# A change to a kernel

A Trainium2 kernel in Tile. Each change is traced through the code before it is run; then its result is given, and at the end why.

## The inputs

From the reference program:

~~~python
D_MODEL = 1024
BATCH = 1
SEQ = 1024
DEPTH = 2
GRID_W = 64
HEAD_DIM = 64
LRU_BLOCKS = 6
LRU_BLOCK_DIM = 64
LRU_WIDTH = LRU_BLOCKS * LRU_BLOCK_DIM
RET_HEADS = 6
RET_WIDTH = RET_HEADS * HEAD_DIM
NA_HEADS = 4
NA_WIDTH = NA_HEADS * HEAD_DIM
MIX_WIDTH = LRU_WIDTH + RET_WIDTH + NA_WIDTH
IN_WIDTH = 2 * LRU_WIDTH + 4 * RET_WIDTH + 3 * NA_WIDTH
CONV_WIDTH = 4
LRU_C = 8.0
LRU_A_MIN = 0.9
LRU_A_MAX = 0.999
RET_CHUNK = 128
ROPE_BASE = 10000.0
GN_EPS = 1e-6
NA_MAX_KH = 8
NA_KW = 16
NA_QB = 16
NA_KS = NA_QB + NA_KW
D_FF = -(-8 * D_MODEL // (3 * 256)) * 256
DEEPNORM_ALPHA = (2 * DEPTH) ** 0.25
DEEPNORM_BETA = (8 * DEPTH) ** -0.25
LN_EPS = 1e-5
kernel_name = "hybrid_lru_retention_natten_deepnorm_encoder"
_drawn_inputs = setup_inputs
def setup_inputs(seed: int = 0) -> dict:
    key = jax.random.key(seed)
    ks = jax.random.split(key, 20)
    def nrm(k, shape, scale):
        return jax.random.normal(k, shape, jnp.float32) * scale
    x = nrm(ks[0], (BATCH, SEQ, D_MODEL), 1.0)
    w_in = nrm(ks[1], (DEPTH, D_MODEL, IN_WIDTH), D_MODEL ** -0.5)
    conv_w = nrm(ks[2], (DEPTH, CONV_WIDTH, LRU_WIDTH), CONV_WIDTH ** -0.5)
    conv_b = nrm(ks[3], (DEPTH, LRU_WIDTH), 0.01)
    lru_w_a = nrm(ks[4], (DEPTH, 2, LRU_BLOCKS, LRU_BLOCK_DIM, LRU_BLOCK_DIM), LRU_BLOCK_DIM ** -0.5)
    lru_b_a = nrm(ks[5], (DEPTH, 2, LRU_WIDTH), 0.01)
    lru_w_x = nrm(ks[6], (DEPTH, 2, LRU_BLOCKS, LRU_BLOCK_DIM, LRU_BLOCK_DIM), LRU_BLOCK_DIM ** -0.5)
    lru_b_x = nrm(ks[7], (DEPTH, 2, LRU_WIDTH), 0.01)
    a_pow = jax.random.uniform(ks[8], (DEPTH, 2, LRU_WIDTH), jnp.float32, minval=LRU_A_MIN, maxval=LRU_A_MAX)
    a0 = a_pow ** (1.0 / LRU_C)
    lru_lam = jnp.log(a0) - jnp.log1p(-a0)
    ret_gn_w = 1.0 + nrm(ks[9], (DEPTH, RET_WIDTH), 0.02)
    na_rpb = nrm(ks[10], (DEPTH, NA_HEADS, 2 * NA_MAX_KH - 1, 2 * NA_KW - 1), 0.02)
    w_out = nrm(ks[11], (DEPTH, MIX_WIDTH, D_MODEL), MIX_WIDTH ** -0.5 * DEEPNORM_BETA)
    ln1_g = 1.0 + nrm(ks[12], (DEPTH, D_MODEL), 0.02)
    ln1_b = nrm(ks[13], (DEPTH, D_MODEL), 0.01)
    w_gate = nrm(ks[14], (DEPTH, D_MODEL, D_FF), D_MODEL ** -0.5)
    w_up = nrm(ks[15], (DEPTH, D_MODEL, D_FF), D_MODEL ** -0.5)
    w_down = nrm(ks[16], (DEPTH, D_FF, D_MODEL), D_FF ** -0.5 * DEEPNORM_BETA)
    ln2_g = 1.0 + nrm(ks[17], (DEPTH, D_MODEL), 0.02)
    ln2_b = nrm(ks[18], (DEPTH, D_MODEL), 0.01)
    return {'x': x, 'w_in': w_in, 'conv_w': conv_w, 'conv_b': conv_b,
            'lru_w_a': lru_w_a, 'lru_b_a': lru_b_a, 'lru_w_x': lru_w_x, 'lru_b_x': lru_b_x,
            'lru_lam': lru_lam, 'ret_gn_w': ret_gn_w, 'na_rpb': na_rpb, 'w_out': w_out,
            'ln1_g': ln1_g, 'ln1_b': ln1_b, 'w_gate': w_gate, 'w_up': w_up, 'w_down': w_down,
            'ln2_g': ln2_g, 'ln2_b': ln2_b}
def setup_inputs(seed=0):
    import zlib
    import numpy as np
    out = dict(_drawn_inputs(seed))
    spreads = {}
    factors = {'lru_b_a': 64.0,
     'lru_b_x': 64.0,
     'ret_gn_w': 8.0,
     'na_rpb': 64.0,
     'ln1_b': 2.867,
     'ln2_b': 2.851,
     'conv_b': 3.005}
    for name, (base, spread) in spreads.items():
        noise = np.random.default_rng([zlib.crc32(name.encode()), seed]).standard_normal(out[name].shape)
        drawn = base * np.exp(spread * noise) if base else spread * noise
        out[name] = jnp.asarray(drawn.astype(out[name].dtype))
    for name, factor in factors.items():
        out[name] = (out[name] * factor).astype(out[name].dtype)
    return out
~~~

## The kernel

This version passes the check below. Parts that the changes do not touch are left out, as marked.

~~~python
from contextlib import ExitStack
import numpy as np
import concourse.bass as bass
import concourse.tile as tile
from concourse import mybir
from concourse._compat import with_exitstack
F32 = mybir.dt.float32
F32R = mybir.dt.float32r
AF = mybir.ActivationFunctionType
ALU = mybir.AluOpType
PSUM = bass.MemoryType.PSUM
DRAM = bass.MemoryType.DRAM
P = 128
D = 1024
SEQ = 1024
DEPTH = 2
KC = D // P
FC = 22
ALPHA = float((2 * DEPTH) ** 0.25)
LN_EPS = 1e-5
GN_EPS = 1e-6
NEG = -1.0e30
NCOL = 27
S_RQ, S_RK, S_RG, S_NQ, S_NK, S_LX, S_LG = 0, 3, 6, 9, 11, 13, 16
NSTAT = 19
COLS = (0, 8, 24, 32)
TYPES = (0, 1, 1, 2)
OFFS = (0, -8, -16)
GELU_C = float(np.sqrt(2.0 / np.pi))
def weave(*lists):
    todo = [((i + 0.5) / len(st), n, f) for n, st in enumerate(lists) for i, f in enumerate(st)]
    for _, _, f in sorted(todo, key=lambda t: t[:2]):
        f()
class Trunk:
    def __init__(self, ctx, tc, a):
        self.tc, self.nc, self.a = tc, tc.nc, a
        pool = lambda name, bufs, **kw: ctx.enter_context(tc.tile_pool(name=name, bufs=bufs, **kw))
# ... lines 38 to 40 left out
        self.bp = pool("bp", 3)
        self.wp = pool("wp", 4)
        self.sp = pool("sp", 6)
        self.mp = pool("mp", 8)
        self.dp = pool("dp", 1, space=DRAM)
        self.pm = pool("pm", 1, space=PSUM)
        self.n = 0
        self.rush = 400
    def nm(self, s):
        self.n += 1
        return f"{s}_{self.n}"
    def T(self, s, dt=F32, shape=(P, 1024)):
        return self.tp.tile(list(shape), dt, name=self.nm(s), tag="T")
    def X(self, s):
        return self.xp.tile([P, KC, 512], F32R, name=self.nm(s), tag="X")
    def S(self, s):
        return self.sp.tile([P, 512], F32, name=self.nm(s), tag="S")
    def M(self, s, w):
        return self.mp.tile([P, w], F32, name=self.nm(s), tag=f"m{w}")
    def ps(self, s, tag="mm"):
        return self.pm.tile([P, 512], F32, name=self.nm(s), tag=tag, bufs={"mm": 2, "mx": 3, "mo": 1, "ml": 2}[tag])
    def px_(self, s):
        return self.ps(s, "mx")
    def order(self, later, earlier):
        self.tc.add_manual_dep(
            later.ins,
            earlier.ins.name,
            mybir.DependencyInfo(mybir.DependencyClass.NoSync, mybir.DependencyReason.DATA),
            reason="order",
        )
    def mm(self, out, lhsT, rhs, start, stop):
        return self.nc.tensor.matmul(out, lhsT=lhsT, rhs=rhs, start=start, stop=stop)
    def hi(self, out, src, scale=1.0):
        return self.nc.scalar.activation(out, src, AF.Copy, scale=scale)
    def lo(self, out, src, hi, eng=None):
        return (eng or self.nc.vector).tensor_tensor(out=out, in0=src, in1=hi.bitcast(F32), op=ALU.subtract)
    def wload(self, src, n=1024):
        nc = self.nc
        raw = self.wp.tile([P, 1024], F32, name=self.nm("wraw"), tag="wraw", bufs=3)
        nc.sync.dma_start(raw[:, :n], src)
        wh = self.wp.tile([P, 1024], F32R, name=self.nm("wh"), tag="wh")
        wl = self.wp.tile([P, 1024], F32R, name=self.nm("wl"), tag="wl")
        with self.tc.high_priority(offset=self.rush):
            self.hi(wh[:, :n], raw[:, :n])
            self.lo(wl[:, :n], raw[:, :n], wh[:, :n])
        return wh, wl
    def setup(self):
        nc, a = self.nc, self.a
        def const(name, shape, src):
            t = self.cp.tile(shape, F32, name=name, tag=name)
            nc.sync.dma_start(t, src)
            return t
        self.ident = const("ident", [P, P], a["c_ident"])
# ... lines 94 to 98 left out
        self.half = self.cp.tile([P, 8], F32, name="half", tag="half")
        nc.gpsimd.memset(self.half, -0.5)
        self.gneps = self.cp.tile([P, 1], F32, name="gneps", tag="gneps")
        nc.vector.memset(self.gneps, GN_EPS)
        c = self.cols
        z = self.cp.tile([P, DEPTH, 6], F32, name="z", tag="z")
        e = self.cp.tile([P, DEPTH, 6], F32, name="e", tag="e")
        s = self.cp.tile([P, DEPTH, 6], F32, name="s", tag="s")
        s2 = self.cp.tile([P, DEPTH, 6], F32, name="s2", tag="s2")
        w = self.cp.tile([P, DEPTH, 6], F32, name="w", tag="w")
        lam = c[:, :, 18:24]
        V = nc.vector
        V.tensor_scalar(z, lam, -1.0, None, op0=ALU.mult)
        V.tensor_tensor(out=e, in0=lam, in1=z, op=ALU.min)
        nc.scalar.activation(e, e, AF.Exp)
        V.tensor_scalar(w, e, 2.0, None, op0=ALU.add)
        V.reciprocal(w, w)
        V.tensor_tensor(out=s, in0=e, in1=w, op=ALU.mult)
        V.tensor_tensor(out=s2, in0=s, in1=s, op=ALU.mult)
        V.memset(w, 1.0 / 17.0)
        for n in (15, 13, 11, 9, 7, 5, 3, 1):
            V.tensor_tensor(out=w, in0=w, in1=s2, op=ALU.mult)
            V.tensor_scalar(w, w, 1.0 / n, None, op0=ALU.add)
        V.tensor_tensor(out=s, in0=s, in1=w, op=ALU.mult)
        V.tensor_scalar(z, z, 0.0, 4.0, op0=ALU.max, op1=ALU.mult)
        self.c4 = self.cp.tile([P, DEPTH, 6], F32, name="c4", tag="c4")
        self.n4 = self.cp.tile([P, DEPTH, 6], F32, name="n4", tag="n4")
        V.scalar_tensor_tensor(out=self.c4, in0=s, scalar=8.0, in1=z, op0=ALU.mult, op1=ALU.add)
        V.tensor_scalar(self.n4, self.c4, -1.0, None, op0=ALU.mult)
        self.hb = self.cp.tile([P, DEPTH, 12], F32, name="hb", tag="hb")
        V.tensor_scalar(self.hb, c[:, :, 6:18], 0.5, None, op0=ALU.mult)
        self.vd = self.dp.tile([DEPTH, SEQ, 256], F32, name="vd", tag="vd")
        self.yd = self.dp.tile([5, P, SEQ], F32, name="yd", tag="yd")
        self.xd = self.dp.tile([SEQ, D], F32, name="xd", tag="xd")
    def bias(self):
        nc, a = self.nc, self.a
        self.U = self.dp.tile([DEPTH, 4, 16, 3, 480], F32, name="ubias", tag="ubias")
        u = [self.T("u", shape=(P, 2, 480)), self.T("u", shape=(P, 2, 480))]
        for cq in range(16):
            o = 15 - cq
            nc.sync.dma_start(u[0][cq::16, :, :].rearrange("p t (r k) -> p (t r) k", k=32), a["p_rpb"][:, 0:30, o : o + 32])
            nc.sync.dma_start(u[1][cq::16, 0, :].rearrange("p (r k) -> p r k", k=32), a["p_rpb"][:, 30:45, o : o + 32])
        for ty in range(3):
            ut = u[ty // 2][:, ty % 2, :].rearrange("p (r k) -> p r k", k=32)
            nc.gpsimd.tensor_tensor(
                out=ut, in0=ut, in1=self.cmask[:, ty : ty + 1, :].to_broadcast([P, 15, 32]), op=ALU.add
            )
            nc.sync.dma_start(
                self.U.rearrange("l h c t x -> (l h c) t x")[:, ty, :], u[ty // 2][:, ty % 2, :]
            )
    def ret_tables(self, after):
        nc, a = self.nc, self.a
        self.cos, self.sin = self.T("cos"), self.T("sin")
        self.decay, self.qw = self.T("decay", shape=(P, 6, P)), self.T("qw", shape=(P, 3, 2, P))
        for t, n in ((self.cos, "cos"), (self.sin, "sin"), (self.decay, "decay"), (self.qw, "qw")):
            d = nc.sync.dma_start(t, a["c_" + n])
            if after is not None:
                self.order(d, after)
    def load_x(self):
        nc = self.nc
        self.XH = [self.X("xh"), self.X("xh")]
        self.XL = [self.X("xl"), self.X("xl")]
        for hf in range(2):
            for k2 in range(4):
                raw = self.T("xraw", shape=(P, 2, 512))
                nc.scalar.dma_start(raw, self.a["x_t"][:, 2 * k2 : 2 * k2 + 2, hf * 512 : hf * 512 + 512])
                h = self.XH[hf][:, 2 * k2 : 2 * k2 + 2, :]
                self.hi(h, raw)
                self.lo(self.XL[hf][:, 2 * k2 : 2 * k2 + 2, :], raw, h)
    def proj(self, w, s):
        wh, wl = w
        out = []
        for hf in range(2):
            ps = self.ps(s)
            for k in range(KC):
                for i, (w_, x_) in enumerate(((wh, self.XH), (wh, self.XL), (wl, self.XH))):
                    self.mm(ps, w_[:, k * P : (k + 1) * P], x_[hf][:, k, :], k == 0 and i == 0, k == KC - 1 and i == 2)
            out.append(ps)
        return out
    def projw(self, f, s):
        return self.proj(self.wload(self.a["w_st"][self.l, f]), s)
    def proj_nat(self, name, n, per, evac):
        ws = [self.wload(self.a[name][self.l, i], per * n) for i in range(KC // per)]
        for tt in range(8):
            hf, c = tt // 4, (tt % 4) * P
            ps = self.ps(name)
            for k in range(KC):
                wh, wl = ws[k // per]
                o = (k % per) * n
                for i, (x_, w_) in enumerate(((self.XH, wh), (self.XL, wh), (self.XH, wl))):
                    self.mm(ps[:, :n], x_[hf][:, k, c : c + P], w_[:, o : o + n], k == 0 and i == 0, k == KC - 1 and i == 2)
            evac(tt, ps)
    def lru_main(self, c, z):
        A = self.nc.scalar
        def f(s, key):
            def step():
                ps = self.projw(s + c, key)
                z[key] = self.T(key)
                with self.tc.high_priority(offset=self.rush):
                    for hf in range(2):
                        A.activation(z[key][:, hf * 512 : hf * 512 + 512], ps[hf], AF.Copy)
            return step
        return [f(S_LX, "xs"), f(S_LG, "gx")]
    def lru_mix(self, c, z, ys):
        nc, l, V, A = self.nc, self.l, self.nc.vector, self.nc.scalar
        cw = lambda j: self.convw[:, l, c, j : j + 1]
        def conv():
            xs, xc = z["xs"], self.T("xc")
            V.tensor_scalar(xc, xs, cw(2), cw(4), op0=ALU.mult, op1=ALU.add)
            for j, sh in ((0, 2), (1, 1)):
                V.scalar_tensor_tensor(out=xc[:, sh:], in0=xs[:, : SEQ - sh], scalar=cw(j), in1=xc[:, sh:], op0=ALU.mult, op1=ALU.add)
            V.scalar_tensor_tensor(out=xc[:, : SEQ - 1], in0=xs[:, 1:], scalar=cw(3), in1=xc[:, : SEQ - 1], op0=ALU.mult, op1=ALU.add)
            xh, xl = self.T("xch", F32R), self.T("xcl", F32R)
            self.hi(xh, xc)
            self.lo(xl, xc, xh)
            z["xc"], z["xh"], z["xl"] = xc, xh, xl
            z["g"] = self.wload(self.a["w_lru"][l, c], 512)
        def gate(d, g):
            def step():
                gh, gl = z["g"]
                tg = self.T("tg")
                o = (d * 2 + g) * P
                for hf in range(2):
                    ps = self.ps("lg", "ml")
                    sl = slice(hf * 512, hf * 512 + 512)
                    self.mm(ps, gh[:, o : o + P], z["xh"][:, sl], True, False)
                    self.mm(ps, gh[:, o : o + P], z["xl"][:, sl], False, False)
                    self.mm(ps, gl[:, o : o + P], z["xh"][:, sl], False, True)
                    b = g * 6 + d * 3 + c
                    A.activation(tg[:, sl], ps, AF.Tanh, scale=0.5, bias=self.hb[:, l, b : b + 1])
                z["t", d, g] = tg
            return step
        def rates(d):
            def step():
                tr, ti = z["t", d, 0], z["t", d, 1]
                c4 = self.c4[:, l, d * 3 + c : d * 3 + c + 1]
                n4 = self.n4[:, l, d * 3 + c : d * 3 + c + 1]
                at, q = self.T("a"), self.T("q")
                A.activation(at, tr, AF.Exp, scale=n4, bias=n4)
                A.activation(tr, tr, AF.Tanh, scale=c4, bias=c4)
                nc.gpsimd.tensor_tensor(out=q, in0=at, in1=at, op=ALU.mult)
                V.scalar_tensor_tensor(out=q, in0=q, scalar=1.0, in1=tr, op0=ALU.add, op1=ALU.mult)
                V.scalar_tensor_tensor(out=ti, in0=ti, scalar=1.0, in1=z["xc"], op0=ALU.add, op1=ALU.mult)
                z["a", d], z["q", d] = at, q
            return step
        def scan(d):
            def step():
                tr, ti, at, q = z["t", d, 0], z["t", d, 1], z["a", d], z["q", d]
                A.activation(q, q, AF.Sqrt, scale=0.25)
                nc.gpsimd.tensor_tensor(out=q, in0=q, in1=ti, op=ALU.mult)
                if d == 0:
                    V.tensor_tensor_scan(tr, at, q, 0.0, op0=ALU.mult, op1=ALU.add)
                else:
                    V.tensor_tensor_scan(tr[:, ::-1], at[:, ::-1], q[:, ::-1], 0.0, op0=ALU.mult, op1=ALU.add)
            return step
        def gelu():
            gx, gt = z["gx"], self.T("gt")
            nc.gpsimd.tensor_tensor(out=gt, in0=gx, in1=gx, op=ALU.mult)
            V.tensor_scalar(gt, gt, 0.044715, 1.0, op0=ALU.mult, op1=ALU.add)
            V.tensor_tensor(out=gt, in0=gt, in1=gx, op=ALU.mult)
            A.activation(gt, gt, AF.Tanh, scale=GELU_C)
            V.scalar_tensor_tensor(out=gx, in0=gt, scalar=1.0, in1=gx, op0=ALU.add, op1=ALU.mult)
        def out():
            y, yb = z["t", 0, 0], z["t", 1, 0]
            nc.gpsimd.tensor_tensor(out=y, in0=y, in1=yb, op=ALU.add)
            V.scalar_tensor_tensor(out=y, in0=y, scalar=0.5, in1=z["gx"], op0=ALU.mult, op1=ALU.mult)
            ys[c] = y
        return [conv, gate(0, 0), gate(0, 1), rates(0), gate(1, 0), gate(1, 1), gelu, rates(1), scan(0), scan(1), out]
    def ret_v(self):
        V, A = self.nc.vector, self.nc.scalar
        self.vc = [self.T("vc", shape=(P, 8, P)) for _ in range(3)]
        def evac(tt, ps):
            v6 = ps[:, :384].rearrange("p (h e) -> p h e", e=64)
            m = self.M("vm", 6)
            V.tensor_reduce(out=m, in_=v6, op=ALU.add, axis=mybir.AxisListType.X)
            V.tensor_scalar(m, m, 1.0 / 64.0, None, op0=ALU.mult)
            for pr in range(3):
                V.tensor_tensor(
                    out=self.vc[pr][:, tt, :].rearrange("p (h e) -> p h e", e=64),
                    in0=v6[:, 2 * pr : 2 * pr + 2, :],
                    in1=m[:, 2 * pr : 2 * pr + 2].unsqueeze(2).to_broadcast([P, 2, 64]),
                    op=ALU.subtract,
                )
        self.proj_nat("w_rv", 384, 2, evac)
    def ret_main(self, pr, z):
        nc, V, A = self.nc, self.nc.vector, self.nc.scalar
        def rope(s, key, scale):
            def step():
                ps = self.projw(s + pr, key)
                raw, sw = self.T(key), self.T(key + "sw")
                with self.tc.high_priority(offset=self.rush):
                    for hf in range(2):
                        A.activation(raw[:, hf * 512 : hf * 512 + 512], ps[hf], AF.Copy, scale=scale)
                for qd in range(4):
                    nc.sync.dma_start(sw[qd * 32 : qd * 32 + 32, :], raw[(qd ^ 1) * 32 : (qd ^ 1) * 32 + 32, :])
                nc.gpsimd.tensor_tensor(out=raw, in0=raw, in1=self.cos, op=ALU.mult)
                V.tensor_tensor(out=sw, in0=sw, in1=self.sin, op=ALU.mult)
                V.tensor_tensor(out=raw, in0=raw, in1=sw, op=ALU.add)
                z[key] = raw
            return step
        def gate():
            pg = self.projw(S_RG + pr, "rg")
            sg = self.T("sg")
            with self.tc.high_priority(offset=self.rush):
                for hf in range(2):
                    sl = slice(hf * 512, hf * 512 + 512)
                    A.activation(sg[:, sl], pg[hf], AF.Tanh, scale=0.5)
                    V.scalar_tensor_tensor(out=sg[:, sl], in0=sg[:, sl], scalar=1.0, in1=pg[hf], op0=ALU.add, op1=ALU.mult)
            z["sg"] = sg
        return [rope(S_RQ, "rq", 1.0), rope(S_RK, "rk", 0.125), gate]
    def ret_mix(self, pr, z, ys):
        nc, l, V, A, G = self.nc, self.l, self.nc.vector, self.nc.scalar, self.nc.gpsimd
        blk = lambda t, w: t.rearrange("p (n i) -> p n i", i=w)
        def trans():
            kT = self.T("kT", shape=(P, 8, P))
            for n4 in range(2):
                pt = self.px_("pkT")
                for n in range(4):
                    c = (n4 * 4 + n) * P
                    nc.tensor.transpose(pt[:, n * P : (n + 1) * P], z["rk"][:, c : c + P], self.ident)
                A.activation(kT[:, n4 * 4 : n4 * 4 + 4, :], blk(pt, P), AF.Copy)
            z["kT"] = kT
            z["kv"] = self.T("kvs", shape=(P, 8, 2, 64))
        def kv(n4):
            def step():
                w = self.T("vw", shape=(P, 4, 2, 2, 64))
                for d in range(2):
                    G.tensor_tensor(
                        out=w[:, :, :, d, :],
                        in0=self.vc[pr][:, n4 * 4 : n4 * 4 + 4, :].rearrange("p n (h e) -> p n h e", e=64),
                        in1=self.kw[:, None, 2 * pr : 2 * pr + 2, d : d + 1].to_broadcast([P, 4, 2, 64]),
                        op=ALU.mult,
                    )
                kv = self.px_("kv")
                for n in range(4):
                    for h in range(2):
                        self.mm(kv[h * 64 : h * 64 + 64, n * P : (n + 1) * P], z["kT"][:, n4 * 4 + n, h * 64 : h * 64 + 64],
                                w[:, n, h, :, :].rearrange("p d e -> p (d e)"), True, True)
                A.activation(z["kv"][:, n4 * 4 : n4 * 4 + 4, :, :], kv.rearrange("p (n d e) -> p n d e", d=2, e=64), AF.Copy)
            return step
        def states():
            st, gp = z["kv"], self.gch[:, pr : pr + 1]
            for n in range(1, 7):
                V.scalar_tensor_tensor(out=st[:, n, 0, :], in0=st[:, n - 1, 0, :], scalar=gp, in1=st[:, n, 0, :], op0=ALU.mult, op1=ALU.add)
                m = 7 - n
                V.scalar_tensor_tensor(out=st[:, m, 1, :], in0=st[:, m + 1, 1, :], scalar=gp, in1=st[:, m, 1, :], op0=ALU.mult, op1=ALU.add)
            ys[3 + pr] = self.T("yret")
        def half(n4):
# ... lines 347 to 363 left out
            def scores():
                w["sd"] = []
                for h in range(2):
                    s = self.px_("s")
                    hp = slice(h * 64, h * 64 + 64)
                    for n in range(4):
                        c = (n4 * 4 + n) * P
                        self.mm(s[:, n * P : (n + 1) * P], z["rk"][hp, c : c + P], z["rq"][hp, c : c + P], True, True)
                    t = self.S("sd")
                    V.tensor_tensor(out=blk(t, P), in0=blk(s, P),
                                    in1=self.decay[:, 2 * pr + h : 2 * pr + h + 1, :].to_broadcast([P, 4, P]), op=ALU.mult)
                    w["sd"].append(t)
            def outs():
                o = self.px_("o")
                last = None
                for n in range(4):
                    m = n4 * 4 + n
                    c = slice(n * P, (n + 1) * P)
                    ops = []
                    if m > 0:
                        ops.append((o[:, c], w["bd"][0][:, c], w["qd"][0][:, c]))
                    if m < 7:
                        ops.append((o[:, c], w["bd"][1][:, c], w["qd"][1][:, c]))
                    for h in range(2):
                        hp = slice(h * 64, h * 64 + 64)
                        ops.append((o[hp, c], self.vc[pr][:, m, hp], w["sd"][h][:, c]))
                    for i, (out, lh, rh) in enumerate(ops):
                        ins = self.mm(out, lh, rh, i == 0, i >= len(ops) - 2)
                        if last is not None:
                            self.order(ins, last)
                        last = ins
                sq = self.S("sq")
                A.activation(sq, o, AF.Square)
                w["o"], w["sq"] = o, sq
            def gnorm():
                sq = w["sq"]
                pv = self.px_("var")
                self.mm(pv, self.bones, sq, True, True)
                A.activation(sq, pv, AF.Ln, bias=self.gneps)
                A.activation(sq, sq, AF.Exp, scale=-0.5)
                V.tensor_tensor(out=sq, in0=w["o"], in1=sq, op=ALU.mult)
                V.scalar_tensor_tensor(out=ys[3 + pr][:, sl], in0=sq, scalar=self.gnw[:, l, pr : pr + 1], in1=z["sg"][:, sl],
                                       op0=ALU.mult, op1=ALU.mult)
            return [cross, scores, outs, gnorm]
        def spill():
            nc.sync.dma_start(self.yd[pr], ys[3 + pr])
        return [trans, kv(0), kv(1), states] + half(0) + half(1) + [spill]
    def na_main(self, pr, z):
        nc, V = self.nc, self.nc.vector
        def f(s0, s):
            def step():
                ps = self.projw(s0 + pr, s)
                h, lo = self.T(s + "h", F32R), self.T(s + "l", F32R)
                ctx = self.tc.high_priority(offset=self.rush)
                ctx.__enter__()
                for hf in range(2):
                    sl = slice(hf * 512, hf * 512 + 512)
                    if s == "nq":
                        src = ps[hf].rearrange("p (r b c) -> p b r c", b=4, c=16)
                        dst = lambda t: t[:, sl].rearrange("p (b r c) -> p b r c", b=4, c=16)
                        self.hi(dst(h), src)
                        self.lo(dst(lo), src, dst(h))
                    else:
                        self.hi(h[:, sl], ps[hf], 0.125)
                        V.scalar_tensor_tensor(out=lo[:, sl], in0=ps[hf], scalar=0.125, in1=h[:, sl].bitcast(F32), op0=ALU.mult, op1=ALU.subtract)
                ctx.__exit__(None, None, None)
                z[s] = (h, lo)
            return step
        return [f(S_NQ, "nq"), f(S_NK, "nk")]
    def na_v(self):
        nc, l = self.nc, self.l
        vt = [self.T("nv", shape=(P, 4, 256)) for _ in range(2)]
        def evac(tt, ps):
            with self.tc.high_priority(offset=self.rush):
                nc.scalar.activation(vt[tt // 4][:, tt % 4, :], ps[:, :256], AF.Copy)
            if tt % 4 == 3:
                nc.sync.dma_start(
                    self.vd[l, (tt // 4) * 512 : (tt // 4) * 512 + 512, :].rearrange("(t p) e -> p t e", p=P), vt[tt // 4]
                )
        self.proj_nat("w_nv", 256, 4, evac)
        self.na_win()
    def na_win(self):
        nc, l = self.nc, self.l
        self.vwin = []
        src = self.vd[l].rearrange("(r c) e -> r c e", c=64)
        for g in range(4):
            w = self.T("vwin", shape=(P, 4, 256))
            for cw in range(4):
                nc.sync.dma_start(w[:, cw, :], src[4 * g : 4 * g + 4, COLS[cw] : COLS[cw] + 32, :])
            self.vwin.append(w)
    def na_table(self, head, hf):
        nc, l = self.nc, self.l
        tab = self.bp.tile([P, 3, 384], F32, name=self.nm("tab"), tag="tab")
        nc.gpsimd.memset(tab, NEG)
        for r in range(8):
# ... lines 459 to 461 left out
            rs = rst - 4 * hf
            nc.sync.dma_start(
                tab[r * 16 : r * 16 + 16, :, rs * 32 : rs * 32 + 256],
                self.U[l, head, :, :, dr0 * 32 : dr0 * 32 + 256],
            )
        return tab
    def na_mix(self, pr, z, ys):
        nc, V, A = self.nc, self.nc.vector, self.nc.scalar
        w = {}
        def scores(h, hf, cb):
            def step():
                if h == 0 and hf == 0 and cb == 0:
                    ys[6 + pr] = self.T("yna")
                if cb == 0:
                    w["tab"] = self.na_table(2 * pr + h, hf)
                (qh, ql), (kh, kl) = z["nq"], z["nk"]
                grid = lambda t: t.rearrange("p (r c) -> p r c", c=64)
                hp = slice(h * 64, h * 64 + 64)
                s = self.px_("ns")
                c0 = COLS[cb]
                for i, (a, b) in enumerate(((qh, kh), (ql, kh), (qh, kl))):
                    self.mm(s[:, :384], a[hp, hf * 512 + cb * P : hf * 512 + cb * P + P],
                            grid(b)[hp, hf * 4 : hf * 4 + 12, c0 : c0 + 32], i == 0, i == 2)
                p = self.S("np")
                mx, sm = self.M("mx", 1), self.M("sm", 1)
                V.tensor_tensor_reduce(out=p[:, :384], in0=s[:, :384], in1=w["tab"][:, TYPES[cb], :], scale=1.0,
                                       scalar=-3.0e38, op0=ALU.add, op1=ALU.max, accum_out=mx)
                V.tensor_scalar(mx, mx, -1.0, None, op0=ALU.mult)
                A.activation(p[:, :384], p[:, :384], AF.Exp, bias=mx, accum_out=sm)
                V.reciprocal(sm, sm)
                V.tensor_scalar(p[:, :384], p[:, :384], sm, None, op0=ALU.mult)
                w[h, hf, cb] = p
            return step
        def values(h, hf, cb):
            def step():
                hp = slice(h * 64, h * 64 + 64)
                if cb == 0:
                    w["o"] = self.ps("no", "mo")
                    w["last"] = None
                o, p = w["o"], w[h, hf, cb]
                pt = self.px_("npt")
                for g in range(3):
                    nc.tensor.transpose(pt[:, g * P : (g + 1) * P], p[:, g * P : (g + 1) * P], self.ident)
                pT = self.S("npT")
                A.activation(pT[:, :384], pt[:, :384], AF.Copy)
                for g in range(3):
                    gg = hf + g
                    ins = self.mm(o[hp, cb * P : (cb + 1) * P], self.vwin[gg][:, cb, (2 * pr + h) * 64 : (2 * pr + h) * 64 + 64],
                                  pT[:, g * P : (g + 1) * P], g == 0, g == 2)
                    if w["last"] is not None:
                        self.order(ins, w["last"])
                    w["last"] = ins
                if cb == 3:
                    A.activation(
                        ys[6 + pr][hp, hf * 512 : hf * 512 + 512].rearrange("p (r b c) -> p b r c", b=4, c=16),
                        o[hp, :].rearrange("p (b r c) -> p b r c", b=4, c=16), AF.Copy,
                    )
            return step
        tiles = [(h, hf, cb) for h in range(2) for hf in range(2) for cb in range(4)]
        steps = []
        for i in range(len(tiles) + 2):
            if i < len(tiles):
                steps.append(scores(*tiles[i]))
            if i >= 2:
                steps.append(values(*tiles[i - 2]))
        steps.append(lambda: nc.sync.dma_start(self.yd[3 + pr], ys[6 + pr]))
        return steps
    def gb(self, which):
        g, b = self.T("lng"), self.T("lnb")
        ds = []
        for t, n in ((g, "g"), (b, "b")):
            ds.append(self.nc.sync.dma_start(t, self.a[f"ln{which}_{n}"][self.l : self.l + 1, :].to_broadcast([P, D])))
        return g, b, ds
    def norm(self, r, g, b):
        nc, V = self.nc, self.nc.vector
# ... lines 537 to 541 left out
        rs = self.M("rs", 1)
        V.tensor_scalar(rs, mv[:, 1:2], LN_EPS, None, op0=ALU.add)
        nc.gpsimd.tensor_tensor(out=rs, in0=rs, in1=self.half[:, :1], op=ALU.pow)
        nm = self.M("nm", 1)
        V.scalar_tensor_tensor(out=nm, in0=mv[:, 0:1], scalar=-1.0, in1=rs, op0=ALU.mult, op1=ALU.mult)
        nc.scalar.activation(r, r, AF.Identity, scale=rs, bias=nm)
        nc.gpsimd.tensor_tensor(out=r, in0=r, in1=g, op=ALU.mult)
        V.tensor_tensor(out=r, in0=r, in1=b, op=ALU.add)
    def to_xT(self, tt, r):
        nc = self.nc
        hf, c = tt // 4, (tt % 4) * P
        for k4 in range(2):
            pt = self.ps("xt", "ml")
            for k in range(4):
                kk = k4 * 4 + k
                nc.tensor.transpose(pt[:, k * P : (k + 1) * P], r[:, kk * P : (kk + 1) * P], self.ident)
            src = pt.rearrange("p (k t) -> p k t", t=P)
            h = self.XH[hf][:, k4 * 4 : k4 * 4 + 4, c : c + P]
            self.hi(h, src)
            self.lo(self.XL[hf][:, k4 * 4 : k4 * 4 + 4, c : c + P], src, h)
    def layer(self, l):
        nc, tc, V, A = self.nc, self.tc, self.nc.vector, self.nc.scalar
        self.l = l
        ys = {}
        self.ret_tables(self.mark)
        R, N, L = [{}, {}, {}], [{}, {}], [{}, {}, {}]
        m = self.ret_main(0, R[0])
        for f in (m[0], m[1], self.ret_v, m[2]):
            f()
        if l == 0:
            self.bias()
        weave(self.ret_main(1, R[1]), self.ret_mix(0, R[0], ys))
        weave(self.ret_main(2, R[2]), self.ret_mix(1, R[1], ys))
        weave([self.na_v] + self.na_main(0, N[0]), self.ret_mix(2, R[2], ys))
        weave(self.na_main(1, N[1]) + self.lru_main(0, L[0]), self.na_mix(0, N[0], ys))
        weave(self.lru_main(1, L[1]), self.lru_mix(0, L[0], ys), self.na_mix(1, N[1], ys))
        weave(self.lru_main(2, L[2]), self.lru_mix(1, L[1], ys))
        YH = [self.X("yh"), self.X("yh")]
        YL = [self.X("yl"), self.X("yl")]
        ws = {}
        def ysplit(i):
            if i >= 3:
                ys[i] = self.T("yback")
                nc.sync.dma_start(ys[i], self.yd[i - 3])
            for hf in range(2):
                sl = slice(hf * 512, hf * 512 + 512)
                self.hi(YH[hf][:, i, :], ys[i][:, sl])
                last = self.lo(YL[hf][:, i, :], ys[i][:, sl], YH[hf][:, i, :])
            return last
        def wout(chunks, evac):
            return [lambda tt=tt: wout_t(chunks, evac, tt) for tt in range(8)]
        def wout_t(chunks, evac, tt):
            if tt == 0:
                for i in chunks:
                    ws[i] = self.wload(self.a["w_out"][l, i * P : (i + 1) * P, :])
            if True:
                hf, c = tt // 4, (tt % 4) * P
                for fh in range(2):
                    ps = self.ps("wo")
                    f = slice(fh * 512, fh * 512 + 512)
                    for j, i in enumerate(chunks):
                        for q, (y_, w_) in enumerate(((YH, 0), (YL, 0), (YH, 1))):
                            self.mm(ps, y_[hf][:, i, c : c + P], ws[i][w_][:, f], j == 0 and q == 0, j == len(chunks) - 1 and q == 2)
                    evac(tt, f, ps)
        for i in (3, 4, 5, 6):
            last = ysplit(i)
        res = []
        for tt in range(8):
            r = self.T("res")
            src = self.a["x"] if l == 0 else self.xd
            self.order(nc.sync.dma_start(r, src[tt * P : (tt + 1) * P, :]), last)
            res.append(r)
        def ev0(tt, f, ps):
            V.scalar_tensor_tensor(out=res[tt][:, f], in0=res[tt][:, f], scalar=ALPHA, in1=ps, op0=ALU.mult, op1=ALU.add)
        weave(wout((3, 4, 5, 6), ev0), self.lru_mix(2, L[2], ys))
        for i in (7, 0, 1, 2):
            last = ysplit(i)
        g, b, ds = self.gb(1)
        for d_ in ds:
            self.order(d_, last)
        self.XH = [None, None]
        self.XL = [None, None]
        def ev1(tt, f, ps):
            V.tensor_tensor(out=res[tt][:, f], in0=res[tt][:, f], in1=ps, op=ALU.add)
            if f.start:
                self.norm(res[tt], g, b)
                if tt % 4 == 0:
                    self.XH[tt // 4], self.XL[tt // 4] = self.X("x1h"), self.X("x1l")
                self.to_xT(tt, res[tt])
        weave(wout((7, 0, 1, 2), ev1))
        NG = FC // 2
        hid = {}
        def up(gi):
            for f in (2 * gi, 2 * gi + 1):
                pg = self.proj(self.wload(self.a["w_gate"][l, f]), "gate")
                pu = self.proj(self.wload(self.a["w_up"][l, f]), "up")
                hh, hl = self.T("hidh", F32R), self.T("hidl", F32R)
                for hf in range(2):
                    sl = slice(hf * 512, hf * 512 + 512)
                    s = self.S("silu")
                    A.activation(s, pg[hf], AF.Silu)
                    V.tensor_tensor(out=s, in0=s, in1=pu[hf], op=ALU.mult)
                    self.hi(hh[:, sl], s)
                    self.lo(hl[:, sl], s, hh[:, sl], nc.gpsimd)
                hid[f] = (hh, hl)
        lastg = {}
        def down(gi, fs):
            ws = {f: self.wload(self.a["w_down"][l, f * P : (f + 1) * P, :]) for f in fs}
            for tt in range(8):
                for fh in range(2):
                    ps = self.ps("dn")
                    e = slice(fh * 512, fh * 512 + 512)
                    t = slice(tt * P, (tt + 1) * P)
                    for j, f in enumerate(fs):
                        (hh, hl), (wh, wl) = hid[f], ws[f]
                        for q, (h_, w_) in enumerate(((hh, wh), (hl, wh), (hh, wl))):
                            self.mm(ps, h_[:, t], w_[:, e], j == 0 and q == 0, j == len(fs) - 1 and q == 2)
                    r = res[tt][:, e]
                    if gi == 0:
                        V.scalar_tensor_tensor(out=r, in0=r, scalar=ALPHA, in1=ps, op0=ALU.mult, op1=ALU.add)
                    else:
                        lastg["i"] = V.tensor_tensor(out=r, in0=r, in1=ps, op=ALU.add)
                if gi == NG - 1:
                    finish(tt)
        def finish(tt):
            g, b = gb2
            self.norm(res[tt], g, b)
            if l == DEPTH - 1:
                nc.sync.dma_start(self.a["out"][tt * P : (tt + 1) * P, :], res[tt])
                return
            self.mark = nc.sync.dma_start(self.xd[tt * P : (tt + 1) * P, :], res[tt])
            if tt % 4 == 0:
                self.XH[tt // 4], self.XL[tt // 4] = self.X("x2h"), self.X("x2l")
            self.to_xT(tt, res[tt])
# ... lines 676 to 680 left out
        g, b, ds = self.gb(2)
        gb2 = (g, b)
        for d_ in ds:
# ... lines 684 to 686 left out
def trunk(ctx: ExitStack, tc: tile.TileContext, **a):
    t = Trunk(ctx, tc, a)
    t.mark = None
# ... lines 690 to 693 left out
    cw = t.cp.tile([P, DEPTH, 3, 5], F32, name="convw", tag="convw")
    nc.sync.dma_start(cw, a["p_conv"])
    t.convw = cw
    gw = t.cp.tile([P, DEPTH, 3], F32, name="gnw", tag="gnw")
# ... lines 698 to 711 left out
    cos, sin = np.cos(ang).astype(f), np.sin(ang).astype(f)
# ... lines 713 to 719 left out
    qw = np.zeros((P, 3, 2, P), f)
    for pr in range(3):
# ... lines 722 to 729 left out
    for pr in range(3):
# ... lines 731 to 746 left out
    def stat(w):
        n = w.shape[2] // P
        return ca(w.reshape(DEPTH, KC, P, n, P).transpose(0, 3, 2, 1, 4).reshape(DEPTH, n, P, KC * P))
    def nat(w, per):
        n = w.shape[2]
        return ca(w.reshape(DEPTH, KC // per, per, P, n).transpose(0, 1, 3, 2, 4).reshape(DEPTH, KC // per, P, per * n))
# ... lines 753 to 778 left out
def kernel(**inputs):
# ... lines 780 to 783 left out
    for name, v in {**pack(inputs), **constants()}.items():
        arrays[f"in_{name}_dram"] = v
        args[name] = nc.dram_tensor(f"in_{name}_dram", v.shape, F32, kind="ExternalInput").ap()
    args["out"] = nc.dram_tensor("out_0_dram", (SEQ, D), F32, kind="ExternalOutput").ap()
# ... lines 788 to 792 left out
~~~

## The check

Each version is built for the chip and then run in the instruction-level simulator with its race detector on. The run must end, and the outputs must be finite and agree with the reference within bounds. A version can fail by a data race, a semaphore race, a deadlock, NaN or inf, wrong values, a read of memory that it has not written, or a refusal by the build. The simulator fills memory that was never written with NaN and refuses most reads of bytes that still belong to an earlier tile. Tile gives a tile its slot at its first write; tiles of one tag take their slots in the order in which the code first writes them, while other ready work may be reordered; a deadlock over slots is found when the kernel is built.

## Change 1, to the kernel above

~~~diff
--- before.py
+++ after.py
@@ -128,7 +128,7 @@
         self.hb = self.cp.tile([P, DEPTH, 12], F32, name="hb", tag="hb")
         V.tensor_scalar(self.hb, c[:, :, 6:18], 0.5, None, op0=ALU.mult)
         self.vd = self.dp.tile([DEPTH, SEQ, 256], F32, name="vd", tag="vd")
-        self.yd = self.dp.tile([5, P, SEQ], F32, name="yd", tag="yd")
+        self.yd = self.dp.tile([6, P, SEQ], F32, name="yd", tag="yd")
         self.xd = self.dp.tile([SEQ, D], F32, name="xd", tag="xd")
     def bias(self):
         nc, a = self.nc, self.a
@@ -146,14 +146,16 @@
             nc.sync.dma_start(
                 self.U.rearrange("l h c t x -> (l h c) t x")[:, ty, :], u[ty // 2][:, ty % 2, :]
             )
-    def ret_tables(self, after):
+    def ret_tables(self):
         nc, a = self.nc, self.a
         self.cos, self.sin = self.T("cos"), self.T("sin")
+        for t, n in ((self.cos, "cos"), (self.sin, "sin")):
+            nc.sync.dma_start(t, a["c_" + n])
+    def ret_tables2(self):
+        nc, a = self.nc, self.a
         self.decay, self.qw = self.T("decay", shape=(P, 6, P)), self.T("qw", shape=(P, 3, 2, P))
-        for t, n in ((self.cos, "cos"), (self.sin, "sin"), (self.decay, "decay"), (self.qw, "qw")):
-            d = nc.sync.dma_start(t, a["c_" + n])
-            if after is not None:
-                self.order(d, after)
+        for t, n in ((self.decay, "decay"), (self.qw, "qw")):
+            nc.sync.dma_start(t, a["c_" + n])
     def load_x(self):
         nc = self.nc
         self.XH = [self.X("xh"), self.X("xh")]
@@ -165,10 +167,10 @@
                 h = self.XH[hf][:, 2 * k2 : 2 * k2 + 2, :]
                 self.hi(h, raw)
                 self.lo(self.XL[hf][:, 2 * k2 : 2 * k2 + 2, :], raw, h)
-    def proj(self, w, s):
+    def proj(self, w, s, halves=(0, 1)):
         wh, wl = w
         out = []
-        for hf in range(2):
+        for hf in halves:
             ps = self.ps(s)
             for k in range(KC):
                 for i, (w_, x_) in enumerate(((wh, self.XH), (wh, self.XL), (wl, self.XH))):
@@ -262,7 +264,7 @@
             y, yb = z["t", 0, 0], z["t", 1, 0]
             nc.gpsimd.tensor_tensor(out=y, in0=y, in1=yb, op=ALU.add)
             V.scalar_tensor_tensor(out=y, in0=y, scalar=0.5, in1=z["gx"], op0=ALU.mult, op1=ALU.mult)
-            ys[c] = y
+            nc.sync.dma_start(self.yd[c], y)
         return [conv, gate(0, 0), gate(0, 1), rates(0), gate(1, 0), gate(1, 1), gelu, rates(1), scan(0), scan(1), out]
     def ret_v(self):
         V, A = self.nc.vector, self.nc.scalar
@@ -406,30 +408,29 @@
                                        op0=ALU.mult, op1=ALU.mult)
             return [cross, scores, outs, gnorm]
         def spill():
-            nc.sync.dma_start(self.yd[pr], ys[3 + pr])
+            nc.sync.dma_start(self.yd[3 + pr], ys[3 + pr])
         return [trans, kv(0), kv(1), states] + half(0) + half(1) + [spill]
     def na_main(self, pr, z):
         nc, V = self.nc, self.nc.vector
-        def f(s0, s):
-            def step():
-                ps = self.projw(s0 + pr, s)
-                h, lo = self.T(s + "h", F32R), self.T(s + "l", F32R)
-                ctx = self.tc.high_priority(offset=self.rush)
-                ctx.__enter__()
-                for hf in range(2):
-                    sl = slice(hf * 512, hf * 512 + 512)
+        def f(hf, s):
+            def step():
+                if hf == 0:
+                    z["w", s] = self.wload(self.a["w_st"][self.l, (S_NQ if s == "nq" else S_NK) + pr])
+                    z[s] = self.T(s + "h", F32R), self.T(s + "l", F32R)
+                ps = self.proj(z["w", s], s, (hf,))[0]
+                h, lo = z[s]
+                sl = slice(hf * 512, hf * 512 + 512)
+                with self.tc.high_priority(offset=self.rush):
                     if s == "nq":
-                        src = ps[hf].rearrange("p (r b c) -> p b r c", b=4, c=16)
+                        src = ps.rearrange("p (r b c) -> p b r c", b=4, c=16)
                         dst = lambda t: t[:, sl].rearrange("p (b r c) -> p b r c", b=4, c=16)
                         self.hi(dst(h), src)
                         self.lo(dst(lo), src, dst(h))
                     else:
-                        self.hi(h[:, sl], ps[hf], 0.125)
-                        V.scalar_tensor_tensor(out=lo[:, sl], in0=ps[hf], scalar=0.125, in1=h[:, sl].bitcast(F32), op0=ALU.mult, op1=ALU.subtract)
-                ctx.__exit__(None, None, None)
-                z[s] = (h, lo)
-            return step
-        return [f(S_NQ, "nq"), f(S_NK, "nk")]
+                        self.hi(h[:, sl], ps, 0.125)
+                        V.scalar_tensor_tensor(out=lo[:, sl], in0=ps, scalar=0.125, in1=h[:, sl].bitcast(F32), op0=ALU.mult, op1=ALU.subtract)
+            return step
+        return [f(0, "nq"), f(0, "nk"), f(1, "nq"), f(1, "nk")]
     def na_v(self):
         nc, l = self.nc, self.l
         vt = [self.T("nv", shape=(P, 4, 256)) for _ in range(2)]
@@ -524,7 +525,6 @@
                 steps.append(scores(*tiles[i]))
             if i >= 2:
                 steps.append(values(*tiles[i - 2]))
-        steps.append(lambda: nc.sync.dma_start(self.yd[3 + pr], ys[6 + pr]))
         return steps
     def gb(self, which):
         g, b = self.T("lng"), self.T("lnb")
@@ -563,62 +563,67 @@
         nc, tc, V, A = self.nc, self.tc, self.nc.vector, self.nc.scalar
         self.l = l
         ys = {}
-        self.ret_tables(self.mark)
         R, N, L = [{}, {}, {}], [{}, {}], [{}, {}, {}]
-        m = self.ret_main(0, R[0])
-        for f in (m[0], m[1], self.ret_v, m[2]):
-            f()
+        weave(self.lru_main(0, L[0]))
+        weave(self.lru_main(1, L[1]), self.lru_mix(0, L[0], ys))
         if l == 0:
             self.bias()
+        weave(self.lru_main(2, L[2]), self.lru_mix(1, L[1], ys))
+        m = self.ret_main(0, R[0])
+        weave([self.ret_v, self.ret_tables, m[0]], self.lru_mix(2, L[2], ys))
+        weave(m[1:])
+        self.ret_tables2()
         weave(self.ret_main(1, R[1]), self.ret_mix(0, R[0], ys))
         weave(self.ret_main(2, R[2]), self.ret_mix(1, R[1], ys))
         weave([self.na_v] + self.na_main(0, N[0]), self.ret_mix(2, R[2], ys))
-        weave(self.na_main(1, N[1]) + self.lru_main(0, L[0]), self.na_mix(0, N[0], ys))
-        weave(self.lru_main(1, L[1]), self.lru_mix(0, L[0], ys), self.na_mix(1, N[1], ys))
-        weave(self.lru_main(2, L[2]), self.lru_mix(1, L[1], ys))
-        YH = [self.X("yh"), self.X("yh")]
-        YL = [self.X("yl"), self.X("yl")]
+        m = self.na_mix(0, N[0], ys)
+        weave(self.na_main(1, N[1]), m[:16])
+        YH, YL = [None, None], [None, None]
         ws = {}
-        def ysplit(i):
-            if i >= 3:
-                ys[i] = self.T("yback")
-                nc.sync.dma_start(ys[i], self.yd[i - 3])
-            for hf in range(2):
+        res = {}
+        def ysplit(hf, i):
+            def step():
+                if YH[hf] is None:
+                    YH[hf], YL[hf] = self.X("yh"), self.X("yl")
                 sl = slice(hf * 512, hf * 512 + 512)
-                self.hi(YH[hf][:, i, :], ys[i][:, sl])
-                last = self.lo(YL[hf][:, i, :], ys[i][:, sl], YH[hf][:, i, :])
-            return last
+                if i < 6:
+                    t = self.S("yb")
+                    nc.sync.dma_start(t, self.yd[i, :, sl])
+                else:
+                    t = ys[i][:, sl]
+                self.hi(YH[hf][:, i, :], t)
+                self.lo(YL[hf][:, i, :], t, YH[hf][:, i, :])
+            return step
+        def load_res(tt):
+            res[tt] = self.T("res")
+            src = self.a["x"] if l == 0 else self.xd
+            nc.sync.dma_start(res[tt], src[tt * P : (tt + 1) * P, :])
         def wout(chunks, evac):
             return [lambda tt=tt: wout_t(chunks, evac, tt) for tt in range(8)]
         def wout_t(chunks, evac, tt):
             if tt == 0:
                 for i in chunks:
                     ws[i] = self.wload(self.a["w_out"][l, i * P : (i + 1) * P, :])
-            if True:
-                hf, c = tt // 4, (tt % 4) * P
-                for fh in range(2):
-                    ps = self.ps("wo")
-                    f = slice(fh * 512, fh * 512 + 512)
-                    for j, i in enumerate(chunks):
-                        for q, (y_, w_) in enumerate(((YH, 0), (YL, 0), (YH, 1))):
-                            self.mm(ps, y_[hf][:, i, c : c + P], ws[i][w_][:, f], j == 0 and q == 0, j == len(chunks) - 1 and q == 2)
-                    evac(tt, f, ps)
-        for i in (3, 4, 5, 6):
-            last = ysplit(i)
-        res = []
-        for tt in range(8):
-            r = self.T("res")
-            src = self.a["x"] if l == 0 else self.xd
-            self.order(nc.sync.dma_start(r, src[tt * P : (tt + 1) * P, :]), last)
-            res.append(r)
+            hf, c = tt // 4, (tt % 4) * P
+            if tt not in res:
+                load_res(tt)
+            for fh in range(2):
+                ps = self.ps("wo")
+                f = slice(fh * 512, fh * 512 + 512)
+                for j, i in enumerate(chunks):
+                    for q, (y_, w_) in enumerate(((YH, 0), (YL, 0), (YH, 1))):
+                        self.mm(ps, y_[hf][:, i, c : c + P], ws[i][w_][:, f], j == 0 and q == 0, j == len(chunks) - 1 and q == 2)
+                evac(tt, f, ps)
         def ev0(tt, f, ps):
-            V.scalar_tensor_tensor(out=res[tt][:, f], in0=res[tt][:, f], scalar=ALPHA, in1=ps, op0=ALU.mult, op1=ALU.add)
-        weave(wout((3, 4, 5, 6), ev0), self.lru_mix(2, L[2], ys))
-        for i in (7, 0, 1, 2):
-            last = ysplit(i)
+            with self.tc.high_priority(offset=self.rush):
+                V.scalar_tensor_tensor(out=res[tt][:, f], in0=res[tt][:, f], scalar=ALPHA, in1=ps, op0=ALU.mult, op1=ALU.add)
+        part, rest = (0, 1, 2, 3), (4, 5, 6, 7)
+        wp = wout(part, ev0)
+        weave([ysplit(0, i) for i in part] + wp[:4] + [ysplit(1, i) for i in part] + wp[4:], m[16:] + self.na_mix(1, N[1], ys))
+        for hf in range(2):
+            for i in rest:
+                ysplit(hf, i)()
         g, b, ds = self.gb(1)
-        for d_ in ds:
-            self.order(d_, last)
         self.XH = [None, None]
         self.XL = [None, None]
         def ev1(tt, f, ps):
@@ -628,7 +633,7 @@
                 if tt % 4 == 0:
                     self.XH[tt // 4], self.XL[tt // 4] = self.X("x1h"), self.X("x1l")
                 self.to_xT(tt, res[tt])
-        weave(wout((7, 0, 1, 2), ev1))
+        weave(wout(rest, ev1))
         NG = FC // 2
         hid = {}
         def up(gi):
~~~

### Trace

1. The hunks, in order.
- `yd`: the DRAM tile grows from 5 to 6 slabs of [128, 1024].
- `ret_tables` splits in two: cos/sin, and `ret_tables2` for decay/qw. All four are tag "T", and the `order` edges on `self.mark` go.
- `proj` gains `halves`, with one "mm" tile per half.
- LRU `out` spills y to `yd[c]`, c = 0..2.
- Retention `spill` moves to `yd[3 + pr]`.
- `na_main` becomes four steps, and its "wh"/"wl" pairs live across steps.
- `na_mix` loses its spill, so `ys[6]` and `ys[7]` stay in SBUF.
- `layer`: LRU runs first, and `ret_v`, `ret_tables`, `m[0]` are woven with `lru_mix(2)`. `ysplit` works per half through "S" tiles, `res` loads lazily, the chunks become (0..3) and (4..7), and the `order` edges on `res` and `gb(1)` go.

2. `yd` indices. Writers: `self.yd[c]` fills 0..2 and `self.yd[3 + pr]` fills 3..5. The reader is `self.yd[i, :, sl]` under `if i < 6`, [128, 512] into an "S" tile of [128, 512]. All six spills are traced before the first `ysplit`, and `yd` is a pool tile whose accesses Tile tracks. Chunk i pairs with `w_out` rows `i * P`, the same pairing as before. This closes.

3. The first three weaves. `wp = pool("wp", 4)`, and `wh` and `wl` carry no `bufs` override, so each tag has 4 slots. In `weave(lru_main(1), lru_mix(0))` the steps fall at conv 0.045, xs 0.25, gate(1,1) 0.5, gx 0.75. `z["g"]` is live from conv to gate(1,1), and each `projw` pair is read only inside its own step. At most two pairs are needed at once, well inside four.

4. The fourth weave, `weave([self.ret_v, self.ret_tables, m[0]], self.lru_mix(2, L[2], ys))`. List 0 sits at 0.167, 0.5, 0.833. List 1 has 11 steps at (i + 0.5)/11. The trace order begins: conv 0.045, gate(0,0) 0.136, `ret_v` 0.167, gate(0,1) 0.227, rates(0) 0.318, gate(1,0) 0.409, `ret_tables` 0.5, gate(1,1) 0.5.

5. "wh" demand there.
- conv writes `z["g"] = self.wload(self.a["w_lru"][l, c], 512)`, one slot. Its last reader is the matmul in gate(1,1).
- `ret_v` calls `proj_nat("w_rv", 384, 2, evac)`, so `range(KC // per)` gives 8 // 2 = 4 loads, ws[0..3].
- Each tt reads `ws[k // per]` for k = 0..7, so tt = 0 needs all four, and ws[0] is last read at tt = 7.

That is five tiles for four slots. In write order g, ws[0], ws[1] and ws[2] take the four. ws[0..2] cannot be released before tt = 7, which needs ws[3]. So ws[3] can only take g's slot, after gate(1,1). "wl" has the same count.

6. The passing code also reaches five: `weave(wout((3, 4, 5, 6), ev0), self.lru_mix(2, ...))` traces conv at 0.045 and four `w_out` loads at 0.0625. Why does that not lock? There the stalled work writes "mm" tiles and then `res[tt]`, whose first write, the DMA, is traced before the weave. No first write of tag "T" or "ml" hangs on the fourth load. The gates can run ahead, free g, and let the load in. So a count of five is harmless only if the gates can overtake.

7. Can they overtake `ret_v`? `self.vc = [self.T("vc", ...) for _ in range(3)]` is tag "T". Its first write is in `evac(0, ps)`, `out=self.vc[pr][:, tt, :]`, which reads `ps` after k = 6, 7 and therefore after ws[3]. gate(0,1) creates `tg = self.T("tg")`, first written by `A.activation(tg[:, sl], ps, AF.Tanh, ...)`, which is traced after `ret_v`. Tiles of one tag are first written in code order, so this `tg` waits for the three `vc` writes.

8. Can the later gate matmuls still finish and release g without their activations? `ps = self.ps("lg", "ml")` with `"ml": 2`. gate(0,0) precedes `ret_v`, completes, and frees both slots. gate(0,1) then fills both slots (hf 0 and 1), and their only reader is the blocked activation. gate(1,0) gets no "ml" slot, and gate(1,1), behind it in tag order, gets none either. The cycle runs:
- ws[3] needs g's slot.
- g needs gate(1,1)'s matmuls.
- Those need "ml" slots held by gate(0,1).
- Those slots need the write of `tg`.
- `tg` needs the first write of `vc`.
- `vc` needs ws[3].

The cycle uses only the printed counts 4 and 2 and the tag order, not the number of "T" slots. It stands in layer 0 on every schedule.

9. `na_main`. f(0,"nq") and f(0,"nk") each load a pair, read again in f(1, ·). With `na_v` (8 // 4 = 2 loads) ahead of them, that makes four pairs, and `ret_mix` as printed loads none (`cross` is partly left out). `self.proj(..., (hf,))[0]` returns the single tile. `h` and `lo` have both halves written before `na_mix(pr)` is traced. `m[:16]` reads N[0] only, so weaving it with `na_main(1)` adds no early read.

10. The output weave. `na_mix` now has 32 steps. List 0 has 16 steps and list 1 has 16 + 32. `wp[0]` loads four pairs held to `wp[7]`, and `na_mix` loads none, so four fit four. `ysplit(0, 0..3)` precede `wp[:4]` (hf = 0), and `ysplit(1, 0..3)` precede `wp[4:]` (hf = 1). `ys[6]` and `ys[7]` are read only in `rest`, after the weave. `load_res(tt)` runs before `evac` uses `res[tt]`. "S" has 6 slots: about three `np`, one `npT` and a short-lived `yb`, which fits.

11. Removed edges. The `order` calls were NoSync ordering edges and carried no data wait. The read of `xd` in layer 1 still follows its write in `finish` through the tile's own history. The sizes of the "T" and "X" pools are in the left-out lines of `__init__`, so the peak with eight `res` tiles beside `vwin` and the NA tiles cannot be summed.

12. New operands. The `yb` DMA is F32 to F32 on `nc.sync` with no cast. `hi` and `lo` read SBUF slices starting at partition 0. The spill of y is SBUF to DRAM. None is illegal for its engine.

13. Weighing. Indices, names and operands close in steps 2, 3 and 9 to 12. The one certain fault is the slot cycle of steps 5 to 8, through "wh"/"wl", "ml" and "T", in the fourth weave of layer 0. Possible slot pressure later in the layer cannot be judged and would come after it. The forecast is that the build finds this deadlock over slots before any simulation.

Verdict before the run: it deadlocks (chance of passing: 7 in 100).

### Result

The version deadlocked.

~~~text
DeadlockException: Deadlock detected!
Tile tab_435_2938 (needed by I-2939, InstMemset from kernel.py::458) is waiting for a slot of tag 'tab' of pool 'bp' (bufs=3); all of that tag's slots are held by tab_343_2535, tab_377_2682, tab_405_2832.
Tile w_rv_125_863 (needed by I-864, InstMatmult from kernel.py::72) is waiting for a slot of tag 'mm' of pool 'pm' (bufs=2); all of that tag's slots are held by w_rv_121_801, w_rv_123_832.
Tile lg_143_1068 (needed by I-1069, InstMatmult from kernel.py::72) is waiting for a slot of tag 'ml' of pool 'pm' (bufs=2); all of that tag's slots are held by lg_138_1050, lg_139_1055.
Tile wh_119_797 (needed by I-799, InstActivation from kernel.py::74) is waiting for a slot of tag 'wh' of pool 'wp' (bufs=4); all of that tag's slots are held by wh_101_759, wh_110_779, wh_113_785, wh_116_791.
Tile wraw_167_1249 (needed by I-1250, InstDMACopy from kernel.py::80) is waiting for a slot of tag 'wraw' of pool 'wp' (bufs=3); all of that tag's slots are held by wraw_118_795, wraw_153_1109, wraw_160_1182.
If the tiles on a line above must be live at the same time, raise bufs= for their tag or give some of them another tag.
  line 793, in kernel: with tile.TileContext(nc) as tc:
~~~

## Trying a fix

Steps 5 to 8 found this. `wh_119` is `ws[3]` of `ret_v`; `wh_101` is g, `wh_110`, `wh_113`, `wh_116` are `ws[0..2]`. `lg_138` and `lg_139` are gate(0,1), `lg_143` gate(1,0). `ret_v` must be traced after gate(1,1), but `ret_tables` still before `m[0]`.

~~~diff
--- before.py
+++ after.py
@@ -571,5 +571,5 @@
         weave(self.lru_main(2, L[2]), self.lru_mix(1, L[1], ys))
         m = self.ret_main(0, R[0])
-        weave([self.ret_v, self.ret_tables, m[0]], self.lru_mix(2, L[2], ys))
+        weave([self.ret_tables, m[0], self.ret_v], self.lru_mix(2, L[2], ys))
         weave(m[1:])
         self.ret_tables2()
~~~

`ret_v` now falls at 0.833, after gate(1,1) at 0.5, gelu and rates(1), so g and every `tg` come first; only scan(1) and out follow, and they create no tiles. `m[0]` at 0.5 adds one pair beside g. `ret_tables` at 0.167 still precedes its use of cos and sin. The later weaves, never reached as a whole, need at most four pairs, but their peaks of tag "T" rest on a left-out count. That is the main risk. Chance of passing: 77 in 100.

The patched version passed the check.

The run confirms the forecast: the reordered list passes, so the later "T" peaks fit for the check, though the run measured no slot count; the patched version was not run on a chip. The patch cures the fault. "`ret_v` must be traced after gate(1,1)" is too strong: taking g out of the "wh" and "wl" slots is another place to mend. Given up is most of the interleaving of `ret_v` with `lru_mix(2)`.

## Why change 1 failed

The rule that decides the case is the check's own: tiles of one tag are first written in the order in which the code writes them. A fifth live pair is harmless only while the work that releases one of the first four can overtake.

The original kernel also asked for five, weaving `wout((3, 4, 5, 6), ev0)` with `lru_mix(2)`. There `ev0` wrote `res` tiles whose loads were traced before the weave, so no first write of "T" hung on the fourth load and the gates could run ahead.

On a chip. The build stops while the instructions are being ordered, so no program exists and nothing reaches a chip.

The trace in hindsight. The verdict before the run was right. Steps 5 to 8 decided it, and the message confirms the "wh" holders of step 5 and the "ml" holders of step 8. Step 7's link from `vc` to `tg` is not among the printed lines and rests on the tag-order rule. Step 9 leaned on the partly left-out `cross`, step 11 on the left-out "T" and "X" pool sizes, and step 10's "about three `np`" was an estimate. The patched version keeps all that code and passed, which settles those doubts for the check. No second fault showed.

To carry over. When a change reweaves step lists, count the tiles of each tag live at once against `bufs`. If the count exceeds it, check whether the step that frees a slot needs, directly or through other slots that it waits for, a first write of another tag that is traced after a first write of that tag waiting on the freed slot.
